# A change to a kernel

A Trainium2 kernel in raw Bass. Each change is traced through the code before it is run; then its result is given, and at the end why.

## The inputs

From the reference program:

~~~python
D_MODEL = 1024
BATCH = 1
SEQ = 256
DEPTH = 2
DEC_BATCH = 8
DEC_SEQ = 4
PAST_LEN = 1024
PAGE_SIZE = 128
HEAD_DIM = 64
MIX_W = D_MODEL
CONV_CH = MIX_W // 4
CONV_WIDTH = 31
ATTN_GROUPS = ((128, 1), (512, 4), (2048, 16))
HEADS_PER_GROUP = (MIX_W - CONV_CH) // 2 // HEAD_DIM // len(ATTN_GROUPS)
ATTN_HEADS = HEADS_PER_GROUP * len(ATTN_GROUPS)
ATTN_W = ATTN_HEADS * HEAD_DIM
ATTN_SCALE = HEAD_DIM ** -0.5
RWKV_HEADS = (MIX_W - CONV_CH - ATTN_W) // HEAD_DIM
RWKV_W = RWKV_HEADS * HEAD_DIM
LORA_DECAY = 64
LORA_AAA = 64
LORA_GATE = 128
LNX_EPS = 64e-5
ROPE_THETA = 10000.0
MEM_TOKENS = 256
XATTN_HEADS = 4
XATTN_HEAD_DIM = D_MODEL // XATTN_HEADS
D_FF = 2816
NORM_EPS = 1e-6
A_COLS = 2 * CONV_CH
B_COLS = 3 * ATTN_W
C_COLS = 3 * RWKV_W + LORA_DECAY + LORA_AAA + LORA_GATE
IN_COLS = A_COLS + B_COLS + C_COLS
F32 = jnp.float32
kernel_name = 'hymba_conv_dilated_rwkv7_macaron_step'
~~~

The reference program's inputs, by name, type and shape:

~~~text
x_prompt: float32 [1, 256, 1024]
x_sample: float32 [8, 4, 1024]
cache_conv: float32 [2, 8, 30, 256]
cache_win1_k: float32 [2, 8, 128, 2, 64]
cache_win1_v: float32 [2, 8, 128, 2, 64]
cache_win2_k: float32 [2, 8, 512, 2, 64]
cache_win2_v: float32 [2, 8, 512, 2, 64]
cache_win3_k: float32 [2, 8, 1024, 2, 64]
cache_win3_v: float32 [2, 8, 1024, 2, 64]
state_shift: float32 [2, 8, 1408]
state_wkv: float32 [2, 8, 6, 64, 64]
cache_mem_k: float32 [2, 8, 256, 4, 256]
cache_mem_v: float32 [2, 8, 256, 4, 256]
mem_prompt: float32 [1, 256, 1024]
ffn1_norm: float32 [2, 1024]
ffn1_w_gate: float32 [2, 1024, 2816]
ffn1_w_up: float32 [2, 1024, 2816]
ffn1_w_down: float32 [2, 2816, 1024]
mix_norm: float32 [2, 1024]
w_in: float32 [2, 1024, 3072]
w_out: float32 [2, 1024, 1024]
conv_w: float32 [2, 31, 256]
conv_b: float32 [2, 256]
conv_ln_g: float32 [2, 256]
conv_ln_b: float32 [2, 256]
rwkv_shift_mix: float32 [2, 1408]
rwkv_w0: float32 [2, 384]
rwkv_w_up: float32 [2, 64, 384]
rwkv_a0: float32 [2, 384]
rwkv_a_up: float32 [2, 64, 384]
rwkv_g_up: float32 [2, 128, 384]
rwkv_k_k: float32 [2, 384]
rwkv_k_a: float32 [2, 384]
rwkv_r_k: float32 [2, 6, 64]
rwkv_lnx_g: float32 [2, 384]
rwkv_lnx_b: float32 [2, 384]
xattn_norm: float32 [2, 1024]
mem_norm: float32 [2, 1024]
xattn_w_q: float32 [2, 1024, 1024]
xattn_w_kv: float32 [2, 1024, 2048]
xattn_w_o: float32 [2, 1024, 1024]
ffn2_norm: float32 [2, 1024]
ffn2_w_gate: float32 [2, 1024, 2816]
ffn2_w_up: float32 [2, 1024, 2816]
ffn2_w_down: float32 [2, 2816, 1024]
final_norm: float32 [1024]
~~~

## The kernel

This version passes the check below. Parts that the changes do not touch are left out, as marked.

~~~python
from contextlib import ExitStack
import numpy as np
import concourse.bass as bass
from concourse import mybir
F32 = mybir.dt.float32
F32R = mybir.dt.float32r
ALU = mybir.AluOpType
ACT = mybir.ActivationFunctionType
AX_X = mybir.AxisListType.X
P = 128
DEPTH, D_MODEL, D_FF = 2, 1024, 2816
TP, DEC_BATCH, DEC_SEQ = 256, 8, 4
TS = DEC_BATCH * DEC_SEQ
T = TP + TS
PAST_LEN = 1024
MEM = 256
KT = D_MODEL // P
FT = D_FF // P
HD = 64
TAPS = 31
# ... lines 21 to 28 left out
J = 3
LEVELS = (2, 4, 8, 16, 32)
HC = 2 * J * HD
CHUNKS = 7 * 32 + 8
K_BANKS = (1, 2, 3, 6, 0, 7)
V_BANKS = (6, 7, 6, 7, 0, 1, 2, 3)
LORA_AT, NORM_AT, SPREAD_AT = 11, 13, 17
# ... lines 36 to 41 stand in the diff
IN_SEQ = (10, 11, 12, 13, 14, 15, *range(10), *range(16, IN_TILES))
SLAB = 2048
NSLOT = 4
# ... lines 45 to 47 left out
PRESUM = {"ffn1": KT - 1, "mix": EARLY, "xattn": KT - 1, "ffn2": KT - 1}
# ... lines 49 to 76 left out
UNITS, NUNIT, UNIT_OF_SLAB = {}, 0, {}
# ... lines 78 to 92 left out
PAR, NPAR = {}, 0
# ... lines 94 to 99 left out
CON, NCON = {}, 0
# ... lines 101 to 105 left out
def constants():
# ... lines 107 to 142 left out
    def level(m):
        return (t // (2 * m) == s // (2 * m)) & (t % (2 * m) >= m) & (s % (2 * m) < m)
# ... lines 145 to 167 left out
    def done(self, ins, name=None):
        if ins is not self.last:
            n = 1 + self.left_out
            self.n += n
            ins.then_inc(self.sem, n)
            self.last, self.left_out = ins, 0
        if name is not None and self.recording:
            assert self.at.setdefault(name, self.n) == self.n, name
        return ins
# ... lines 177 to 188 left out
    def value(self, l, name):
        return l * self.total + (self.total + (self.known.get(name, 1) if self.known else 1))
# ... lines 191 to 194 left out
def program(nc, x_in, mem_in, stream, small, consts, conv_hist, wkv_in, copies, outs, known=None):
    (y_out, conv_out, kv_out, shift_out, wkv_p_out, wkv_s_out, memk_out, memv_out) = outs
    known = known or {}
    with ExitStack() as ctx:
# ... lines 199 to 202 left out
        banks8 = ctx.enter_context(nc.psum_tensor("bank", [P, 8, 512], F32))
        bank = [banks8[:, i, :] for i in range(8)]
# ... lines 205 to 208 left out
        h_mem = sb("h_mem", [P, 2, KT, T])
        h_at = nc.sbuf_base - 2 * KT * T * 4
        h, h_free = h_mem[:, 0], h_mem[:, 1]
        h_lo, h_hi = split_at("h_lo", [P, KT, T], h_at), split_at("h_hi", [P, KT, T], h_at + KT * T * 4)
# ... lines 213 to 228 left out
        ident, ones, heads = c("ident", P), c("ones", P), c("heads", P)
# ... lines 230 to 280 left out
        us = take(2, DEC_BATCH * (HIST + DEC_SEQ))
        a_start = top[0]
        a_p, b_p, k_p, r_p = (take(J, T) for _ in range(4))
        gz, oT = (take(J, T) for _ in range(2))
        bon = h_free[:, 0:J, :]
        turned = h_free[:, J, :]
        wend = take(J, 2 + DEC_BATCH)
        wmid1 = take(J, 1)
        mids = take(J, 2)
        shift_o = take(NC_TILES, 1 + DEC_BATCH)
        base2 = top[0]
        f = take(NC_TILES, 1 + TP + DEC_BATCH * (1 + DEC_SEQ))
        wid = 1 + TP + DEC_BATCH * (1 + DEC_SEQ)
        ld, cl, w_c, w_p, w_i = (take(J, T) for _ in range(5))
        aa, kk = (take(J, T) for _ in range(2))
        conv_s = [a[:, 0:TS * TAPS].rearrange("p (b t k) -> p b t k", t=DEC_SEQ, k=TAPS)
                  for a in (f.rearrange("p c t -> p (c t)"), h[:, 4:8, :].rearrange("p c t -> p (c t)"))]
        gates = ld[:, 0:2, :]
        xg_hi, xg_lo = (over(name, ARENA // 8 * 8 - n * KT * T, KT, T) for name, n in (("xg_hi", 2), ("xg_lo", 1)))
        k2 = xs[:, C_K:C_K + J, :]
        tmp = oT
        kk_rows = tmp[0:J * 32, 2, :]
        top[0] = base2
        blocks0 = [take(HC) for _ in range(6)]
# ... lines 305 to 308 left out
        blocks1 = [xs[:, 0:8, :].rearrange("p c t -> p (c t)")[:, i * HC:(i + 1) * HC] for i in range(6)]
        lab, tm, xm, lo, ym, corner = zip(blocks0, blocks1)
# ... lines 311 to 344 left out
        us4 = us.rearrange("p a (b t) -> p a b t", b=DEC_BATCH)
        f_p = f[:, :, 0:1 + TP]
        f_s = f[:, :, 1 + TP:].rearrange("p c (b t) -> p c b t", b=DEC_BATCH)
# ... lines 348 to 352 left out
        tensor_done, vector_done, scalar_done = sem("tensor_done"), sem("vector_done"), sem("scalar_done")
# ... lines 354 to 368 left out
        TL, VL, SL, PL = (Line(s, known.get(n)) for s, n in ((tensor_done, "t"), (vector_done, "v"), (scalar_done, "s"),
                                                             (pool_done, "p")))
# ... lines 371 to 376 left out
        def _(sp):
            first, gains = CON["turn"], PAR["conv_w"]
# ... lines 379 to 385 left out
            sp.dma_start(con[:, 0:first], consts[:, 0:first]).then_inc(start_landed, 16)
            flat = stream.rearrange("l n p c -> (l n) p c")
            for l in range(DEPTH):
                for n in range(0 if l else 1, NSLAB):
# ... lines 390 to 393 left out
                    if l == 0 and n == NSLOT + 4:
                        sp.dma_start(con[:, first:], consts[:, first:]).then_inc(con_landed, 16)
                        sp.dma_start(par_all[:, :, gains:], small[:, :, gains:]).then_inc(con_landed, 16)
                        sp.dma_start(par_all[:, 1:, 0:gains], small[:, 1:, 0:gains]).then_inc(con_landed, 16)
                    for i in PARKED_BEHIND.get(ORDER[n], ()):
                        reader = (("xattn", "ss"), ("q", "cols", KT - 1), ("q", "cols", KT - 1), ("xs", 7))[i]
                        sp.wait_ge(tensor_done, TL.value(l, reader))
# ... lines 401 to 403 left out
                    if n % 5 == 4 and n // 5 < len(copies):
                        src, dst = copies[n // 5]
                        sp.dma_start(dst[l], src[l]).then_inc(copied, 16)
# ... lines 407 to 414 left out
        def _(pool):
            n_stores = [0]
            def store(dst, src, name):
                pool.dma_start(dst, src).then_inc(stored, 16)
# ... lines 419 to 428 left out
            for l in range(DEPTH):
# ... lines 430 to 437 left out
                pool.dma_start(us4[:, :, :, 0:HIST], conv_hist[l]).then_inc(layer_landed, 16)
# ... lines 439 to 472 left out
                pool.wait_ge(vector_done, VL.value(l, "shift_out"))
                store(shift_out[l], shift_o, "shift")
                pool.wait_ge(vector_done, VL.value(l, "roped"))
                pool.wait_ge(scalar_done, SL.value(l, ("in", IN_TILES - 1)))
# ... lines 477 to 501 left out
        def next_unit(u):
            if EXTRA - NW <= u <= EXTRA:
                return u + NW + 1 if u < EXTRA else None
            return u + NW if all(not u < end <= u + NW for end in RUN_ENDS) else None
# ... lines 506 to 511 left out
                return w_more
            return w_hi[:, w_slot(l, u), :], w_lo[:, w_slot(l, u), :]
        def next_or_own(l, tag, k):
            return (l - 1, "next") if tag == "ffn1" and k < EARLY else (l, tag)
        def ffn_banks(t):
            return ((4, 5), (6, 3))[t] if t < 2 else ((t % 2) * 2, (t % 2) * 2 + 1)
        def unit_head(u):
            return u // 2
        def sample_out(a):
            return a[:, :, TP:T].rearrange("p (h a) c -> p a h c", a=2)
        def head_columns():
            return bank[4][:, 0:2 * P].rearrange("p (a h c) -> p a h c", a=2, h=4)
# ... lines 524 to 526 left out
        def _(pe):
# ... lines 528 to 533 left out
            for l in range(DEPTH):
                TL.begin_layer()
                def claim(b, released_by):
                    if free[b] is not None:
                        pe.wait_ge(*free[b])
                    free[b] = reached(l, *released_by)
# ... lines 540 to 545 left out
                def split(u, k):
                    pe.wait_ge(vector_done, VL.value(l, ("lo", u)) if u >= EARLY_UNITS else VL.value(l - 1, ("next", "lo", u)))
                    return tuple(w.rearrange("p (k c) -> p k c", k=k) for w in w_halves(l, u))
# ... lines 549 to 552 left out
                def sum_squares(tag, n=T, squares=sq):
                    first = PRESUM.get(tag, 1)
# ... lines 555 to 557 left out
                    if first > 1:
                        pe.wait_ge(pool_done, PL.value(l, (tag, "added", first - 1)))
# ... lines 560 to 563 left out
                def ffn(tag):
                    for t in range(FT):
# ... lines 566 to 568 left out
                        for b, o in ((gb, 0), (ub, 1)):
                            u = UNITS[tag] + 2 * t + o
                            hi, lo_ = split(u, KT)
                            for k in range(KT):
                                if t == 0 and o == 0:
                                    l_, tag_ = next_or_own(l, tag, k)
                                    pe.wait_ge(vector_done, VL.value(l_, (tag_, "h_lo", k)))
# ... lines 576 to 581 left out
                    for q in range(2 * FT):
# ... lines 583 to 593 left out
                            i = mm3(bank[b][:, 0:T], (hi[:, q % 2, s_], lo_[:, q % 2, s_]), (hid_hi[:, t, :], hid_lo[:, t, :]),
                                    t == 0, t == FT - 1)
                        if q % 2 == 1:
# ... lines 597 to 614 stand in the diff
                    t = IN_SEQ[n]
                    if t in (11, 13):
                        return VL, ("glu", (t - 11) // 2)
                    if n < RAW:
                        return VL, ("raw", n)
                    return SL, ("in", t)
                def project_raw(n):
                    b = IN_BANKS[n % 7]
                    claim(b, in_reader(n))
                    hi, lo_ = split(UNITS["in"] + n, KT)
                    for k in range(KT):
                        if n == 0:
                            pe.wait_ge(vector_done, VL.value(l, ("mix", "x_lo", k)))
# ... lines 628 to 635 stand in the diff
                    project_raw(n)
                project(range(RAW, LORA_AT))
                lora = par_all[:, l, PAR["lora"]:PAR["lora"] + 2 * J * P]
                pe.wait_ge(scalar_done, SL.value(l, "lo_tanh"))
                pe.wait_ge(vector_done, VL.value(l, "lo_gate"))
                for kind, rows, off, src in ((0, slice(0, 64), 0, tmp[0:64, 0, :]), (1, slice(64, P), 0, xs[64:P, C_LO, :]),
                                             (2, slice(0, P), J * P, xs[:, C_G, :])):
                    for j in range(J):
                        b = IN_BANKS[(kind * J + j) % 7]
                        claim(b, (SL, ("lora", kind, j)))
                        i = mm(bank[b][:, 0:T], lora[rows, off + j * P:off + (j + 1) * P], src, start=True, stop=True)
                        TL.done(i, ("lora", kind, j))
                project(range(LORA_AT, NORM_AT))
                claim(7, (SL, "kk_norm"))
                pe.wait_ge(scalar_done, SL.value(l, "kk_sq"))
                for j in range(J):
                    i = mm(bank[7][j * 32:(j + 1) * 32, 0:T], heads[:, HD - 16:HD + 16], w_c[:, j, :], start=True, stop=True)
                TL.done(i, "kk_ss")
                project(range(NORM_AT, SPREAD_AT))
                for j in range(J):
                    b, r_ = SPREAD_BANKS[j], slice(j * 32, (j + 1) * 32)
                    claim(b, (VL, ("kk", j)))
# ... lines 658 to 668 stand in the diff
                    return a[:, j, ct * P:(ct + 1) * P] if ct < 2 else a[:, j, TP:T]
                def hh_rows(a, hh):
                    return a[hh * HD:(hh + 1) * HD]
                pair_of = ((a_p, b_p), (b_p, a_p), (k_p, a_p), (b_p, r_p), (k_p, r_p))
                def pair(ct, kind, banks):
                    for hh in range(2):
                        claim(banks[hh], (VL, ("pair", ct, kind, hh)))
                    for j in range(J):
                        for hh in range(2):
                            i = mm(bank[banks[hh]][:, j * P:(j + 1) * P], hh_rows(tile(pair_of[kind][0], j, ct), hh),
                                   hh_rows(tile(pair_of[kind][1], j, ct), hh), start=True, stop=True)
                            if j == J - 1:
                                TL.done(i, ("pair", ct, kind, hh))
                def token_rows(ct, kind, b):
                    claim(b, (SL, ("tok", ct, kind)))
                    for j in range(J):
                        s_ = vt(j, ct) if kind == 2 else tile((b_p, k_p)[kind], j, ct)
                        i = nc.tensor.transpose(bank[b][:, j * P:(j + 1) * P], s_, ident)
                    TL.done(i, ("tok", ct, kind))
# ... lines 688 to 703 left out
                def block_products(b, lhs, rhs, halves):
                    for h6 in range(2 * J):
                        s_ = slice(h6 * HD, (h6 + 1) * HD)
                        for r_, o_ in halves:
                            i = mm(bank[b][o_, s_], lhs[r_, s_], rhs[r_, s_], start=True, stop=True)
                    return i
                top_, low_ = slice(0, HD), slice(HD, P)
                both = ((top_, top_), (low_, low_))
                def level_y(ct, m):
                    claim(4 * ct, (SL, ("y", ct, m)))
                    if m < len(LEVELS):
                        pe.wait_ge(vector_done, VL.value(l, ("lo", ct, m) if m else ("diag", ct, 0)))
                    pe.wait_ge(vector_done, VL.value(l, ("x", ct, m - 1) if m else ("x0", ct)))
                    if m < len(LEVELS):
                        i = block_products(4 * ct, lo[ct], xm[ct], both)
                    else:
                        i = block_products(4 * ct, corner[ct], xm[ct], ((low_, top_),))
                    TL.done(i, ("y", ct, m))
                def level_inc(ct, m):
                    last = m == len(LEVELS)
                    claim(4 * ct + 1, (SL, ("xfull", ct)) if last else (VL, ("x", ct, m)))
                    pe.wait_ge(scalar_done, SL.value(l, ("y", ct, m)))
                    pe.wait_ge(vector_done, VL.value(l, ("t", ct, m - 1) if m else ("t0", ct)))
                    TL.done(block_products(4 * ct + 1, tm[ct], ym[ct], both[:1] if last else both), ("xinc", ct, m))
                    if last:
                        return
                    claim(6 + ct, (VL, ("t", ct, m)))
                    TL.done(block_products(6 + ct, ym[ct], tm[ct], both[:1] if m == len(LEVELS) - 1 else both), ("tinc", ct, m))
                def right_sides(ct):
                    claim(6, (SL, ("r", ct)))
                    pe.wait_ge(scalar_done, SL.value(l, ("tok", ct, 2)))
                    pe.wait_ge(vector_done, VL.value(l, ("pair", ct, 2, 1)))
                    if ct:
# ... lines 737 to 755 left out
                def outputs_and_state(ct):
# ... lines 757 to 760 left out
                    pe.wait_ge(vector_done, VL.value(l, ("pair", ct, 4, 1)))
# ... lines 762 to 775 left out
                def turn(i6):
# ... lines 777 to 780 left out
                    else:
                        pe.wait_ge(vector_done, VL.value(l, ("raw", RAW - 1)))
# ... lines 783 to 807 stand in the diff
                outputs_and_state(0)
                token_rows(1, 0, 7)
                pair(1, 3, (2, 3))
                pair(1, 4, (0, 1))
                token_rows(1, 1, 2)
                right_sides(1)
# ... lines 814 to 860 left out
                def conv_mean(ch):
                    if ch == 0:
                        claim(2, (VL, "conv_mean"))
                        pe.wait_ge(vector_done, VL.value(l, "conv_p"))
                        pe.wait_ge(vector_done, VL.value(l, ("conv_s", 1)))
# ... lines 866 to 947 left out
                def ln_spread():
                    for j in range(J):
# ... lines 950 to 952 left out
                        r_ = slice(j * 32, (j + 1) * 32)
# ... lines 954 to 961 left out
                def scores(u):
                    hh, qt = divmod(u, 2)
                    n = (qt + 1) * P
                    r_ = slice(hh * HD, (hh + 1) * HD)
# ... lines 966 to 1217 left out
        def _(act):
# ... lines 1219 to 1222 left out
            def copy(out, in_, name=None):
                return SL.done(nc.scalar.copy(out, in_), name)
# ... lines 1225 to 1227 left out
            def next_layer(l):
                at = min(l + 1, DEPTH - 1)
                def unit(u):
# ... lines 1231 to 1233 left out
                    if l >= 0:
                        act.wait_ge(*landed(l + 1, SLAB_OF_UNIT[u][0]))
                        act.wait_ge(tensor_done, TL.value(l, ("unit", NUNIT + u - NW)))
# ... lines 1237 to 1249 left out
            for l in range(DEPTH):
                SL.begin_layer()
                def split(u):
                    if u is None:
                        return
                    act.wait_ge(*landed(l, SLAB_OF_UNIT[u][0]))
                    if u >= NW and u != EXTRA:
                        act.wait_ge(tensor_done, TL.value(l, ("unit", unit_before(u))))
                    elif l and u < NW:
                        act.wait_ge(tensor_done, TL.value(l - 1, ("unit", NUNIT + u - NW)))
                    copy(w_halves(l, u)[0], raw_unit(u), ("hi", u))
# ... lines 1261 to 1266 left out
                def ffn(tag):
                    first = UNITS[tag]
# ... lines 1269 to 1311 left out
                for k in range(KT):
                    if k in (2, 5):
                        split(UNITS["in"] + NW + 1 + (k == 5))
                    act.wait_ge(vector_done, VL.value(l, ("mix", "h", k)))
                    copy(h_hi[:, k, :], h[:, k, :], ("mix", "h_hi", k))
# ... lines 1317 to 1322 left out
                t = IN_SEQ[0]
                SL.done(fn(xs[:, t, 0:TP], f_p[:, t, 1:], ACT.Copy, scale=keep_own[:, t:t + 1]))
                SL.done(fn(bt(xs[:, t, TP:T]), f_s[:, t, :, 1:], ACT.Copy, scale=keep_own[:, t:t + 1]), ("in", t))
# ... lines 1326 to 1332 stand in the diff
                        copy(f_s[:, t, :, 1:], bt(bank[b][:, TP:T]))
                        SL.done(fn(xs[:, t, :], bank[b][:, 0:T], ACT.Copy, scale=keep_own[:, t:t + 1]), ("in", t))
                    else:
                        copy(qkv[:, t - 15, :], bank[b][:, 0:T], ("in", t))
                    split(next_unit(UNITS["in"] + n))
                for n in range(RAW, LORA_AT - 2):
                    project(n)
# ... lines 1340 to 1342 left out
                for n in range(LORA_AT - 2, LORA_AT):
                    project(n)
# ... lines 1345 to 1367 left out
                project(LORA_AT + 2)
                act.wait_ge(scalar_done, SL.value(l, "k_factor"))
                SL.done(fn(aa, aa, ACT.Copy, scale=0.5, bias=0.5), "aa")
                project(LORA_AT + 3)
                act.wait_ge(vector_done, VL.value(l, "centred"))
                SL.done(fn(w_c, cl, ACT.Exp), "w_c")
                SL.done(fn(w_i, cl, ACT.Exp, scale=-1.0), "w_i")
                project(LORA_AT + 4)
# ... lines 1376 to 1394 stand in the diff
                    copy(corner[ct][HD:P].rearrange("p (h c) -> p h c", h=2), banks8[HD:P, b:b + 2, 0:HC // 2], ("lab", ct))
                def level_y(ct, m):
                    r_ = slice(0, P) if m < len(LEVELS) else slice(0, HD)
                    act.wait_ge(tensor_done, TL.value(l, ("y", ct, m)))
                    copy(ym[ct][r_], bank[4 * ct][r_, 0:HC], ("y", ct, m))
                def heads6(a):
                    return a.rearrange("p (h c) -> p h c", h=2 * J)
                def own_blocks(ct):
                    act.wait_ge(vector_done, VL.value(l, ("x", ct, len(LEVELS) - 1)))
# ... lines 1404 to 1406 left out
                def last_block(ct):
                    act.wait_ge(tensor_done, TL.value(l, ("xinc", ct, len(LEVELS))))
                    copy(xfull[ct][0:HD, :, HD:P], heads6(bank[4 * ct + 1][0:HD, 0:HC]), ("xfull", ct))
                def right_sides(ct):
                    act.wait_ge(tensor_done, TL.value(l, ("r", ct)))
                    copy(rm, bank[6][:, 0:J * P], ("r", ct))
                def solved(ct):
                    act.wait_ge(tensor_done, TL.value(l, ("u", ct)))
                    copy(um, bank[7][:, 0:J * P], ("u", ct))
# ... lines 1416 to 1434 stand in the diff
                solved(0)
                token_rows(1, 2, 0)
                outputs(0)
                token_rows(1, 0, 7)
                token_rows(1, 1, 2)
                right_sides(1)
# ... lines 1441 to 1447 left out
                copy(tmp_s.rearrange("p (g t) -> p g t", t=DEC_SEQ), state_reads(0), "s_r0")
# ... lines 1449 to 1491 left out
                def attended(u):
                    hh, qt = divmod(u, 2)
                    act.wait_ge(tensor_done, TL.value(l, ("attn", u)))
                    r_ = slice(hh * HD, (hh + 1) * HD)
# ... lines 1496 to 1560 left out
                for hh in range(2):
                    r_ = slice(hh * HD, (hh + 1) * HD)
# ... lines 1563 to 1573 left out
                def memory_keys(t):
                    act.wait_ge(tensor_done, TL.value(l, ("k", "cols", t)))
# ... lines 1576 to 1590 left out
                def xexp(u):
                    src = bank[u // 2][:, (u % 2) * MEM:(u % 2 + 1) * MEM] if u < 8 else bank[u - 4][:, 0:MEM]
# ... lines 1593 to 1609 left out
                def sample_probs_T():
                    act.wait_ge(vector_done, VL.value(l, "pz_clear"))
                    act.wait_ge(tensor_done, TL.value(l, ("xpT", 8)))
                    for kt in range(2):
                        src = bank[6][:, kt * P:(kt + 1) * P].rearrange("p (h b t) -> p h b t", h=4, b=DEC_BATCH)
# ... lines 1615 to 1653 left out
        def _(dve):
            dve.sem_inc(vector_done, VL.tail)
            tt, ts, stt = nc.vector.tensor_tensor, nc.vector.tensor_scalar, nc.vector.scalar_tensor_tensor
            cp = nc.vector.tensor_copy
# ... lines 1658 to 1662 left out
            def next_layer(l):
                at = min(l + 1, DEPTH - 1)
                def unit(u):
# ... lines 1666 to 1680 left out
            for l in range(DEPTH):
                VL.begin_layer()
                def settle():
                    dve.wait_ge(vector_done, VL.so_far(l))
# ... lines 1685 to 1690 left out
                def split(u):
                    if u is not None:
                        dve.wait_ge(scalar_done, SL.value(l, ("hi", u)))
                        hi, lo_ = w_halves(l, u)
                        low(lo_, raw_unit(u), hi, ("lo", u))
                def normalise(tag, src, dst, rs_, n, parts=None, meanwhile=lambda k: None):
# ... lines 1697 to 1703 left out
                    for k in range(KT + 1):
# ... lines 1705 to 1707 left out
                        if k and parts:
                            dve.wait_ge(scalar_done, SL.value(l, (tag, "h_hi", k - 1)))
                            low(parts[1][:, k - 1, 0:n], dst[:, k - 1, 0:n], parts[0][:, k - 1, 0:n], (tag, "h_lo", k - 1))
                def ffn(tag):
                    first = UNITS[tag]
# ... lines 1713 to 1717 left out
                    for t in range(FT):
# ... lines 1719 to 1723 left out
                        dve.wait_ge(tensor_done, TL.value(l, (tag, "gate", t)))
# ... lines 1725 to 1782 left out
                def shifted(t):
                    dve.wait_ge(scalar_done, SL.value(l, ("in", t)))
                    D(stt(xs[:, t, 0:TP], f_p[:, t, 0:TP], pr("shift", t), xs[:, t, 0:TP], ALU.mult, ALU.add))
                    own = bt(xs[:, t, TP:T])
                    D(stt(own, f_s[:, t, :, 0:DEC_SEQ], pr("shift", t), own, ALU.mult, ALU.add), ("xs", t))
                def gate_in(ch):
                    n = 2 + 2 * ch
                    dve.wait_ge(tensor_done, TL.value(l, ("in", "cols", n)))
                    D(tt(gates[:, ch, :], bank[IN_BANKS[n]][:, 0:T], rs[:], ALU.mult), ("raw", n))
                def gated_unit(ch):
# ... lines 1793 to 1799 left out
                    D(stt(us4[:, ch, :, HIST:], bt(gates[:, ch, TP:T]), 0.5, bt(bank[b][:, TP:T]), ALU.mult, ALU.mult), ("glu", ch))
# ... lines 1801 to 1803 left out
                t = IN_SEQ[0]
                D(tt(f_p[:, t, 1:], bank[IN_BANKS[0]][:, 0:TP], rs[:, 0:TP], ALU.mult))
                D(tt(f_s[:, t, :, 1:], bt(bank[IN_BANKS[0]][:, TP:T]), bt(rs[:, TP:T]), ALU.mult), ("raw", 0))
# ... lines 1807 to 1809 left out
                dve.wait_ge(tensor_done, TL.value(l, ("in", "cols", RAW - 1)))
                D(tt(qkv[:, 0, :], bank[IN_BANKS[RAW - 1]][:, 0:T], rs[:], ALU.mult), ("raw", RAW - 1))
# ... lines 1812 to 1821 stand in the diff
                    settle()
                    D(ts(own, own, pr("conv_b", ch), None, ALU.add), ("conv_s", ch))
                fl = lambda a: a.rearrange("p j t -> p (j t)")
                def decay():
                    dve.wait_ge(scalar_done, SL.value(l, "ld"))
                    D(nc.vector.tensor_tensor_scan(fl(cl), c("scan", J * T), fl(ld), 0.0, ALU.mult, ALU.add))
                    settle()
                    for ct in range(2):
                        D(cp(mids[:, :, ct:ct + 1], cl[:, :, ct * P + 63:ct * P + 64]))
                def centre():
                    settle()
                    for ct in range(2):
                        for j in range(J):
                            D(ts(cl[:, j, ct * P:(ct + 1) * P], cl[:, j, ct * P:(ct + 1) * P], mids[:, j, ct:ct + 1], None,
                                 ALU.subtract), "centred" if (ct, j) == (1, J - 1) else None)
                def key_norms():
                    dve.wait_ge(scalar_done, SL.value(l, "kk_norm"))
                    D(ts(kk_rows, kk_rows, 1e-12, None, ALU.max))
                    settle()
                    D(nc.vector.reciprocal(kk_rows, kk_rows), "kk_rec")
                def keys():
                    for j in range(J):
                        dve.wait_ge(tensor_done, TL.value(l, ("kk_spread", j)))
                        D(stt(kk[:, j, :], xs[:, C_K + j, :], pr("k_k", j), bank[SPREAD_BANKS[j]][:, 0:T], ALU.mult, ALU.mult),
                          ("kk", j))
                    settle()
                    dve.wait_ge(scalar_done, SL.value(l, "k_factor"))
                    D(tt(k2, a_p, k2, ALU.mult))
                def bonus():
                    settle()
                    for j in range(J):
                        D(stt(oT[:, j, :], xs[:, C_R + j, :], pr("r_k", j), k2[:, j, :], ALU.mult, ALU.mult), ("rkr", j))
                def prime():
                    dve.wait_ge(scalar_done, SL.value(l, "w_p"))
                    D(stt(a_p, kk, -1.0, w_p, ALU.mult, ALU.mult))
# ... lines 1857 to 1864 stand in the diff
                    D(tt(ld, cl, ld, ALU.subtract), "before")
# ... lines 1866 to 1902 stand in the diff
                    return a.rearrange("p (j s) -> p j s", j=J)
                def pair(ct, kind, banks):
                    for hh in range(2):
                        src = j3(bank[banks[hh]][:, 0:J * P])
                        dve.wait_ge(tensor_done, TL.value(l, ("pair", ct, kind, hh)))
                        D(tt(j3((lak, lrb, lrk)[kind - 2][:, hh]), src, b3(c("strict" if kind == 2 else "upper", P)), ALU.mult),
                          ("pair", ct, kind, hh))
                def h6(a):
                    return a.rearrange("p (h s) -> p h s", h=2 * J)
                def own_blocks(b):
                    return banks8[:, b:b + 2, HC // 2:HC].rearrange("p h (j s) -> p h j s", j=J)
# ... lines 1914 to 1917 left out
                def first_level(ct):
                    b = 4 * ct
                    dve.wait_ge(tensor_done, TL.value(l, ("diag", ct, 0)))
                    D(tt(hj(tm[ct]), own_blocks(b + 2), every_head(c("level1", HD)), ALU.mult))
# ... lines 1922 to 1924 left out
                    settle()
                    D(tt(h6(xm[ct]), h6(xm[ct]), b3(c("ident64", HD), 2 * J), ALU.add), ("x0", ct))
                    D(tt(h6(tm[ct]), h6(tm[ct]), b3(c("ident64", HD), 2 * J), ALU.add), ("t0", ct))
                def low_blocks(ct, m):
                    if m == 1:
                        dve.wait_ge(scalar_done, SL.value(l, ("lab", ct)))
                    dve.wait_ge(tensor_done, TL.value(l, ("y", ct, m - 1)))
                    D(tt(h6(lo[ct]), h6(lab[ct]), b3(c("levels", HD, at=m * HD), 2 * J), ALU.mult), ("lo", ct, m))
                def level(ct, m):
                    dve.wait_ge(tensor_done, TL.value(l, ("xinc", ct, m)))
                    D(tt(xm[ct], xm[ct], bank[4 * ct + 1][:, 0:HC], ALU.add), ("x", ct, m))
                    r_ = slice(0, HD) if m == len(LEVELS) - 1 else slice(0, P)
                    dve.wait_ge(tensor_done, TL.value(l, ("tinc", ct, m)))
                    D(tt(tm[ct][r_], tm[ct][r_], bank[6 + ct][r_, 0:HC], ALU.add), ("t", ct, m))
                def state(ct):
                    dve.wait_ge(tensor_done, TL.value(l, ("o_state", ct)))
                    if ct:
                        D(tt(st, st, bank[5][:, 0:J * P], ALU.add))
                        settle()
                    for j in range(J):
                        s_ = slice(j * P, (j + 1) * P)
                        D(stt(st[:, s_], st[:, s_] if ct else bank[5][:, s_], wend[:, j, ct:ct + 1], heads, ALU.mult, ALU.mult),
                          ("state", ct) if j == J - 1 else None)
                def rope(i6):
# ... lines 1949 to 1951 left out
                    settle()
                    D(tt(qkv[:, i6, :], qkv[:, i6, :], turned, ALU.add), "roped" if i6 == 2 * G - 1 else None)
                    settle()
                def taps(first, stop):
                    for tap in range(first, stop):
                        settle()
                        for ch in range(2):
                            src = up[:, ch, tap:tap + TP]
                            if tap == POOL_TAPS:
# ... lines 1961 to 1979 stand in the diff
                state(0)
                pair(1, 3, (2, 3))
                pair(1, 4, (0, 1))
                taps(POOL_TAPS + 2, POOL_TAPS + 4)
# ... lines 1984 to 1986 left out
                def own(g, hh):
                    return qkv[hh * HD:(hh + 1) * HD, g, TP:T].rearrange("p (d e t) -> p e d t", e=2, t=DEC_SEQ)
                def query_rows():
                    dve.wait_ge(pool_done, PL.value(l, "q_clear"))
                    q6 = qbd.rearrange("p g (e d h t) -> p g e d h t", e=2, d=4, h=2)
                    for hh in range(2):
                        r_ = slice(hh * HD, (hh + 1) * HD)
# ... lines 1994 to 2062 left out
                def unit(u):
# ... lines 2064 to 2127 left out
                for t in range(KT):
                    dve.wait_ge(tensor_done, TL.value(l, ("out", "cols", t)))
# ... lines 2130 to 2138 left out
                for t in range(KT):
                    dve.wait_ge(tensor_done, TL.value(l, ("q", "cols", t)))
# ... lines 2141 to 2153 left out
                def row_max(hd):
                    src, u = two_units(hd)
# ... lines 2156 to 2159 left out
                def weigh(hd):
                    src, u = two_units(hd)
# ... lines 2162 to 2190 left out
                for t in range(KT):
                    dve.wait_ge(tensor_done, TL.value(l, ("o", "cols", t)))
# ... lines 2193 to 2208 left out
def pack_ffn(i, l, tag):
    gate, up = (i[tag + n][l].reshape(D_MODEL, FT, P) for n in ("_w_gate", "_w_up"))
    both = pack_columns(np.stack([gate, up], 2).reshape(D_MODEL, 2 * D_FF))
# ... lines 2212 to 2236 left out
def pack_small(i, l):
    c0 = in_order()[:NC_TILES * P] - 1664
    def cols(v):
# ... lines 2240 to 2248 left out
def tokens(xp, xs_):
    both = np.concatenate([xp.reshape(TP, D_MODEL), xs_.reshape(TS, D_MODEL)], 0)
# ... lines 2251 to 2272 left out
def build(nc, arrays, known):
# ... lines 2274 to 2276 left out
    for g in (1, 2, 3):
        for n in "kv":
            size = (CACHED[g - 1] - DEC_SEQ) * P
            dst = nc.dram_tensor(f"out_win{g}{n}", (DEPTH, DEC_BATCH, size), F32, kind="ExternalOutput").ap()
# ... lines 2281 to 2321 left out
~~~

## The check

Each version is built for the chip and then run in the instruction-level simulator with its race detector on. The run must end, and the outputs must be finite and agree with the reference within bounds. A version can fail by a data race, a semaphore race, a deadlock, NaN or inf, wrong values, a read of memory that it has not written, or a refusal by the build. The simulator fills memory that was never written with NaN and refuses most reads of bytes that still belong to an earlier tile.

## Change 1, to the kernel above

~~~diff
--- before.py
+++ after.py
@@ -36,6 +36,8 @@
 SPREAD_BANKS = (4, 5, 7)
 RAW = 6
 IN_BANKS = tuple((n + 4) % 7 for n in range(7))
+BONUS_BANKS = (5, 6, 7)
+FIRST_LATE, LATE_BANKS = 22, (2, 3)
 C_LO, C_G, C_K, C_R, C_V = 0, 1, 2, 5, 8
 NC_TILES = 11
 IN_TILES = 24
@@ -597,18 +599,20 @@
                             TL.done(i, ("unit", u))
                         if t == FT - 1:
                             TL.done(i, (tag, "down", half))
-                def columns(tag, first, tiles, src, src_name, banks, reader, waits_at=0):
+                def columns(tag, first, tiles, src, src_name, banks, reader, waits_at=0, part=range(KT)):
                     for t in tiles:
                         b = banks[t % len(banks)]
-                        claim(b, reader(t))
+                        if part[0] == 0:
+                            claim(b, reader(t))
                         hi, lo_ = split(first + t, KT)
-                        for k in range(KT):
+                        for k in part:
                             if t == waits_at:
                                 pe.wait_ge(*reached(l, *src_name(k)))
                             i = mm3(bank[b][:, 0:src[0].shape[2]], (hi[:, k, :], lo_[:, k, :]), (src[0][:, k, :], src[1][:, k, :]),
                                     k == 0, k == KT - 1)
-                        TL.done(i, ("unit", first + t))
-                        TL.done(i, (tag, "cols", t))
+                        if part[-1] == KT - 1:
+                            TL.done(i, ("unit", first + t))
+                            TL.done(i, (tag, "cols", t))
                 ffn("ffn1")
                 pe.wait_ge(con_landed, 48)
                 def in_reader(n):
@@ -628,8 +632,8 @@
                         i = mm3(bank[b][:, 0:T], (hi[:, k, :], lo_[:, k, :]), (xg_hi[:, k, :], xg_lo[:, k, :]), k == 0, k == KT - 1)
                     TL.done(i, ("unit", UNITS["in"] + n))
                     TL.done(i, ("in", "cols", n))
-                def project(tiles):
-                    columns("in", UNITS["in"], tiles, (h_hi, h_lo), lambda k: (VL, ("mix", "h_lo", k)), IN_BANKS, in_reader, RAW)
+                def project(tiles, banks=IN_BANKS, part=range(KT)):
+                    columns("in", UNITS["in"], tiles, (h_hi, h_lo), lambda k: (VL, ("mix", "h_lo", k)), banks, in_reader, RAW, part)
                 project_raw(0)
                 sum_squares("mix")
                 for n in range(1, RAW):
@@ -658,11 +662,11 @@
                     pe.wait_ge(vector_done, VL.value(l, "kk_rec"))
                     TL.done(mm(bank[b][:, 0:T], con[r_, CON["spread"]:CON["spread"] + P], kk_rows[r_], start=True, stop=True),
                             ("kk_spread", j))
-                project(range(SPREAD_AT, IN_TILES))
+                project(range(SPREAD_AT, FIRST_LATE - 1))
                 for j in range(J):
-                    claim(j, (SL, ("bonus", j)))
+                    claim(BONUS_BANKS[j], (SL, ("bonus", j)))
                     pe.wait_ge(vector_done, VL.value(l, ("rkr", J - 1)))
-                    TL.done(mm(bank[j][:, 0:T], heads, oT[:, j, :], start=True, stop=True), ("bonus", j))
+                    TL.done(mm(bank[BONUS_BANKS[j]][:, 0:T], heads, oT[:, j, :], start=True, stop=True), ("bonus", j))
                 def vt(j, ct):
                     return xs[:, C_V + j, ct * P:(ct + 1) * P] if ct < 2 else xs[:, C_V + j, TP:T]
                 def tile(a, j, ct):
@@ -783,25 +787,38 @@
                     i = mm(bank[b][:, 0:T], c("turn", P), qkv[:, i6, :], start=True, stop=True)
                     TL.done(i, ("turn", i6))
                 pe.wait_ge(vector_done, VL.value(l, "primed"))
-                for ct in range(2):
+                def diag_pairs(ct):
                     for kind in range(2):
                         diag_pair(ct, kind, (4 * ct + 2 - 2 * kind, 4 * ct + 3 - 2 * kind))
-                for m in range(len(LEVELS) + 1):
-                    level_y(0, m)
+                diag_pairs(0)
+                project(range(FIRST_LATE - 1, FIRST_LATE))
+                level_y(0, 0)
+                diag_pairs(1)
+                level_inc(0, 0)
+                project(range(FIRST_LATE, FIRST_LATE + 1), LATE_BANKS)
+                level_y(0, 1)
+                level_y(1, 0)
+                project(range(IN_TILES - 1, IN_TILES), LATE_BANKS, range(KT // 2))
+                level_inc(0, 1)
+                level_inc(1, 0)
+                project(range(IN_TILES - 1, IN_TILES), LATE_BANKS, range(KT // 2, KT))
+                pe.wait_ge(vector_done, VL.value(l, "k_and_r"))
+                pair(0, 2, (2, 3))
+                for m in range(1, len(LEVELS)):
+                    level_y(0, m + 1)
                     level_y(1, m)
-                    level_inc(0, m)
-                    if m == 0:
-                        pe.wait_ge(vector_done, VL.value(l, "k_and_r"))
+                    level_inc(0, m + 1)
                     if m < 3:
                         pair(0, 2 + m, (2, 3))
                     elif m == 3:
                         token_rows(0, 2, 2)
                         token_rows(0, 0, 3)
-                    elif m == 4:
+                    else:
                         token_rows(0, 1, 2)
-                    else:
-                        right_sides(0)
                     level_inc(1, m)
+                level_y(1, len(LEVELS))
+                right_sides(0)
+                level_inc(1, len(LEVELS))
                 solved(0)
                 token_rows(1, 2, 0)
                 pair(1, 2, (2, 3))
@@ -1326,7 +1343,7 @@
                 for n in (NW + 4, NW + 5):
                     split(UNITS["in"] + n)
                 def project(n):
-                    t, b = IN_SEQ[n], IN_BANKS[n % 7]
+                    t, b = IN_SEQ[n], IN_BANKS[n % 7] if n < FIRST_LATE else LATE_BANKS[n % 2]
                     act.wait_ge(tensor_done, TL.value(l, ("in", "cols", n)))
                     if t < NC_TILES:
                         copy(f_p[:, t, 1:], bank[b][:, 0:TP])
@@ -1376,19 +1393,17 @@
                 act.wait_ge(vector_done, VL.value(l, "before"))
                 SL.done(fn(w_p, ld, ACT.Exp), "w_p")
                 SL.done(fn(wmid1, mids[:, :, 1:2], ACT.Exp), "w_mid")
-                for n in range(LORA_AT + 5, IN_TILES):
+                for n in range(LORA_AT + 5, FIRST_LATE - 1):
                     project(n)
                 for j in range(J):
                     act.wait_ge(tensor_done, TL.value(l, ("bonus", j)))
-                    copy(bon[:, j, :], bank[j][:, 0:T], ("bonus", j))
+                    copy(bon[:, j, :], bank[BONUS_BANKS[j]][:, 0:T], ("bonus", j))
                 act.wait_ge(vector_done, VL.value(l, "primed"))
                 act.dma_start(wkv_s, wkv_in[l]).then_inc(wkv_landed, 16)
-                for u in range(2):
-                    split(UNITS["out"] + u)
                 def token_rows(ct, kind, b):
                     act.wait_ge(tensor_done, TL.value(l, ("tok", ct, kind)))
                     copy(toks[ct][:, kind], bank[b][:, 0:J * P], ("tok", ct, kind))
-                for ct in range(2):
+                def corners(ct):
                     b = 4 * ct + 2
                     act.wait_ge(vector_done, VL.value(l, ("diag", ct, 0)))
                     copy(lab[ct].rearrange("p (h c) -> p h c", h=2), banks8[:, b:b + 2, HC // 2:HC])
@@ -1416,19 +1431,28 @@
                 def outputs(ct):
                     act.wait_ge(tensor_done, TL.value(l, ("o_state", ct)))
                     copy(oT[:, :, ct * P:(ct + 1) * P], bank[4][:, 0:J * P].rearrange("p (j t) -> p j t", j=J), ("o", ct))
-                for m in range(len(LEVELS)):
-                    level_y(0, m)
+                corners(0)
+                project(FIRST_LATE - 1)
+                level_y(0, 0)
+                corners(1)
+                project(FIRST_LATE)
+                level_y(0, 1)
+                level_y(1, 0)
+                project(IN_TILES - 1)
+                split(UNITS["out"])
+                for m in range(1, len(LEVELS)):
+                    level_y(0, m + 1)
                     level_y(1, m)
-                    if m == 3:
+                    if m == 1:
+                        split(UNITS["out"] + 1)
+                    elif m == 3:
                         token_rows(0, 2, 2)
                         token_rows(0, 0, 3)
-                    elif m == 4:
-                        token_rows(0, 1, 2)
-                level_y(0, len(LEVELS))
                 act.wait_ge(vector_done, VL.value(l, "zeroed"))
                 own_blocks(0)
+                last_block(0)
+                token_rows(0, 1, 2)
                 level_y(1, len(LEVELS))
-                last_block(0)
                 right_sides(0)
                 own_blocks(1)
                 last_block(1)
@@ -1812,10 +1836,13 @@
                 split(UNITS["in"] + NW + 5)
                 shifted(t)
                 def conv_samples(ch):
+                    for t in range(DEC_SEQ):
+                        conv_taps(ch, t)
+                    conv_sums(ch)
+                def conv_taps(ch, t):
                     taps = par[:, PAR["conv_w"] + ch * TAPS:PAR["conv_w"] + (ch + 1) * TAPS].unsqueeze(1)
-                    settle()
-                    for t in range(DEC_SEQ):
-                        D(tt(conv_s[ch][:, :, t, :], us4[:, ch, :, t:t + TAPS], taps.to_broadcast([P, DEC_BATCH, TAPS]), ALU.mult))
+                    D(tt(conv_s[ch][:, :, t, :], us4[:, ch, :, t:t + TAPS], taps.to_broadcast([P, DEC_BATCH, TAPS]), ALU.mult))
+                def conv_sums(ch):
                     settle()
                     own = ycv[:, ch, TP:T]
                     D(nc.vector.tensor_reduce(own, conv_s[ch].rearrange("p b t k -> p (b t) k"), AX_X, ALU.add))
@@ -1857,8 +1884,9 @@
                     D(tt(b_p, kk, aa, ALU.mult))
                     settle()
                     D(tt(b_p, b_p, w_i, ALU.mult), "primed")
-                def keys_and_receptances():
+                def scaled_keys():
                     D(tt(k_p, k2, w_i, ALU.mult))
+                def receptances():
                     D(tt(r_p, xs[:, C_R:C_R + J, :], w_c, ALU.mult), "k_and_r")
                 def before():
                     settle()
@@ -1866,37 +1894,6 @@
                 def gate():
                     dve.wait_ge(scalar_done, SL.value(l, "g_tanh"))
                     D(ts(xs[:, C_G, :], tmp[:, 1, :], 0.5, 0.5, ALU.mult, ALU.add), "lo_gate")
-                for n in range(RAW, IN_TILES):
-                    t = IN_SEQ[n]
-                    if t < NC_TILES:
-                        shifted(t)
-                    split(next_unit(UNITS["in"] + n))
-                    if n == LORA_AT - 3:
-                        gate()
-                    elif n == LORA_AT:
-                        decay()
-                    elif n == LORA_AT + 1:
-                        centre()
-                    elif n == LORA_AT + 2:
-                        key_norms()
-                    elif n == LORA_AT + 3:
-                        before()
-                    elif n == SPREAD_AT - 1:
-                        keys()
-                    elif n == SPREAD_AT:
-                        bonus()
-                    elif n == SPREAD_AT + 1:
-                        prime()
-                    elif n == SPREAD_AT + 2:
-                        keys_and_receptances()
-                dve.wait_ge(scalar_done, SL.value(l, "w_mid"))
-                D(tt(wend[:, :, 0:1], w_c[:, :, P - 1:P], wmid1, ALU.mult))
-                D(cp(wend[:, :, 1:2], w_c[:, :, TP - 1:TP]))
-                D(cp(wend[:, :, 2:], w_c[:, :, TP + DEC_SEQ - 1:T:DEC_SEQ]))
-                D(cp(shift_o[:, :, 0:1], f_p[:, :, TP:TP + 1]))
-                D(cp(shift_o[:, :, 1:], f_s[:, :, :, DEC_SEQ]), "shift_out")
-                conv_samples(0)
-                settle()
                 def b3(mask, n=J):
                     return mask.unsqueeze(1).to_broadcast([mask.shape[0], n, mask.shape[1]])
                 def j3(a):
@@ -1961,19 +1958,59 @@
                                 D(ts(late_taps[:, ch], src, pr("conv_w", ch * TAPS + tap), None, ALU.mult))
                             else:
                                 D(stt(late_taps[:, ch], src, pr("conv_w", ch * TAPS + tap), late_taps[:, ch], ALU.mult, ALU.add))
-                for ct in range(2):
-                    first_level(ct)
+                for n in range(RAW, IN_TILES):
+                    t = IN_SEQ[n]
+                    if t < NC_TILES:
+                        shifted(t)
+                    split(next_unit(UNITS["in"] + n))
+                    if n == LORA_AT - 3:
+                        gate()
+                    elif n == LORA_AT:
+                        decay()
+                    elif n == LORA_AT + 1:
+                        centre()
+                    elif n == LORA_AT + 2:
+                        key_norms()
+                    elif n == LORA_AT + 3:
+                        before()
+                    elif n == SPREAD_AT - 1:
+                        keys()
+                    elif n == SPREAD_AT:
+                        bonus()
+                    elif n == SPREAD_AT + 1:
+                        prime()
+                    elif n == SPREAD_AT + 2:
+                        first_level(0)
+                    elif n == SPREAD_AT + 3:
+                        scaled_keys()
+                        first_level(1)
+                low_blocks(0, 1)
+                level(0, 0)
+                receptances()
+                low_blocks(0, 2)
+                level(0, 1)
+                low_blocks(1, 1)
+                level(1, 0)
                 for ct in range(2):
                     D(nc.vector.memset(xfull[ct][HD:P, :, 0:HD], 0.0), "zeroed" if ct else None)
-                for m in range(len(LEVELS)):
+                pair(0, 2, (2, 3))
+                for m in range(1, len(LEVELS)):
+                    if m < len(LEVELS) - 2:
+                        low_blocks(0, m + 2)
                     if m < len(LEVELS) - 1:
-                        low_blocks(0, m + 1)
-                    level(0, m)
+                        level(0, m + 1)
+                        low_blocks(1, m + 1)
                     if m < 3:
                         pair(0, 2 + m, (2, 3))
-                    if m < len(LEVELS) - 1:
-                        low_blocks(1, m + 1)
                     level(1, m)
+                    conv_taps(0, m - 1)
+                dve.wait_ge(scalar_done, SL.value(l, "w_mid"))
+                D(tt(wend[:, :, 0:1], w_c[:, :, P - 1:P], wmid1, ALU.mult))
+                D(cp(wend[:, :, 1:2], w_c[:, :, TP - 1:TP]))
+                D(cp(wend[:, :, 2:], w_c[:, :, TP + DEC_SEQ - 1:T:DEC_SEQ]))
+                D(cp(shift_o[:, :, 0:1], f_p[:, :, TP:TP + 1]))
+                D(cp(shift_o[:, :, 1:], f_s[:, :, :, DEC_SEQ]), "shift_out")
+                conv_sums(0)
                 conv_samples(1)
                 pair(1, 2, (2, 3))
                 taps(POOL_TAPS, POOL_TAPS + 2)
~~~

### Trace

1. Hunks in order.
 - Constants: `BONUS_BANKS = (5, 6, 7)`, `FIRST_LATE, LATE_BANKS = 22, (2, 3)`.
 - PE `columns`: new `part`; claim only when `part[0] == 0`, done only when `part[-1] == KT - 1`.
 - PE `project`: new `banks` and `part`.
 - PE bonus: banks 0..2 become 5..7. Only tiles 17..20 come before it.
 - PE levels: tiles 21, 22 and 23 (in halves) are woven into the level chain; chain 0 runs one level ahead of chain 1.
 - ACT: `project` picks banks, `corners(ct)` is split out, the order is changed, and the splits of `out` units move.
 - DVE: `conv_samples` is split up, `keys_and_receptances` is split up, and the n loop moves below the helpers with `first_level` inside it. `wend` and `shift_out` move after the levels.

2. Bank agreement. PE `banks[t % len(banks)]` with t = n: `IN_BANKS[n % 7]` is (n%7+4)%7. n=17 gives 0, 18 gives 1, 19 gives 2, 20 gives 3, 21 gives 4. For 22, `LATE_BANKS[0]` = 2; for 23, bank 3. ACT uses `LATE_BANKS[n % 2]` for n >= 22: 22 gives 2 and 23 gives 3. The two agree. Before each bank's reuse `claim` waits on the previous reader and records the next one.

3. Claims along PE order.
 - Bonus on 5, 6, 7: tile 15 used bank 5 (15%7=1), tile 16 bank 6, and spreads used 4, 5, 7 with reader ("kk", j). ACT copies bonus j from `bank[BONUS_BANKS[j]]`, which matches.
 - `diag_pairs(0)`: kind 0 uses (2,3), kind 1 uses (0,1). These follow tiles 19, 20 and 17, 18 with ACT readers ("in", t).
 - Tile 21 takes bank 4. Its previous user is spread 0.
 - `level_y(0,0)` claims bank 0, so the reader of diag kind 1 must be done.
 - `diag_pairs(1)`: kind 0 uses (6,7), kind 1 uses (4,5). Bank 4 waits for tile 21's ACT reader, banks 6 and 7 for the bonus copies.
 - `level_inc(0,0)`: banks 1 and 6. Bank 6 holds diag(1,0), read by `first_level(1)` on DVE and `corners(1)` on ACT.

4. ACT against PE for deadlock. ACT runs tiles ..20, bonus, primed wait, `corners(0)` (after DVE ("diag",0,0)), project(21), y(0,0), `corners(1)`, project(22), y(0,1), y(1,0), project(23). PE runs diag(0), tile 21, y(0,0), diag(1), inc(0,0), 22, y(0,1), y(1,0), 23 first half, inc(0,1), inc(1,0), 23 second half.
 - Does `corners(1)` need anything later on PE? It needs DVE ("diag",1,0), which needs diag(1). PE has issued that after y(0,0), which needs x0 from DVE `first_level(0)`. No cycle there.
 - Tile 22 on bank 2 waits for the reader of diag(0,0), `corners(0)` or the DVE reader, which is earlier on both.

5. DVE order. The loop runs n=6..23, with a `split(next_unit(UNITS["in"] + n))` at each n. `first_level(0)` is at n=19 (SPREAD_AT+2) and `first_level(1)` at n=20. The splits wait on ACT ("hi", u), and ACT issues those in its `project(n)` through `split(next_unit(UNITS["in"] + n))`.
 - At n=19 and 20, DVE waits for ACT's hi of those units. ACT's project(19) and project(20) come before bonus, so they complete.
 - `first_level(0)` at n=19 comes after prime at 18. PE waits for "primed" before diag(0), after the bonus matmuls. Those need rkr, written at n=17.
 - n=20: `split(next_unit(20))` needs ACT project(20), which needs PE tile 20, issued before the bonus. Then `first_level(1)` needs diag(1), which needs tile 21's ACT reader on bank 4. That needs PE tile 21, whose weight halves come from an earlier lo split.
 - n=21: DVE's split, if not None, needs ACT project(21), which precedes `corners(1)`. n=22: project(22) follows `corners(1)`, which needs DVE diag(1,0), done at n=20. n=23: ACT project(23) follows y(0,1) and y(1,0).

6. Is y(0,1) reachable while DVE stands in the loop at n=23? PE `level_y(0,1)` waits for `("lo", 0, 1)` and `("x", 0, 0)`. DVE produces these by `low_blocks(0, 1)` and `level(0, 0)`, placed after the whole loop. At n=23 DVE executes `split(next_unit(UNITS["in"] + 23))`. If the result is not None it waits for ACT ("hi", that unit), which ACT issues inside project(23), behind its own `level_y(0, 1)`. That would be a cycle: DVE waits for ACT hi, ACT for PE y(0,1), PE for DVE x(0,0).
 - `next_unit(u)` returns `u + NW` only if no run end lies in (u, u+NW]. RUN_ENDS is left out, but the moved ACT line shows the "out" units split explicitly: `split(UNITS["out"])` comes after project(23). A run ending at the end of "in" therefore makes the last NW tiles return None, since end = UNITS["in"]+24 lies in (u, u+NW] for u = +23.
 - The out splits by hand fit that: the first units after "in" are not produced by `next_unit`. The first `if` branch, the EXTRA window, has values not printed. So the cycle closes only if tile 23 falls in it.

7. Same question at n=22: ACT's project(22) precedes y(0,1), so that split has no cycle even when not None. It needs PE tile 22, which needs inc(0,0) issued earlier. `level_inc(0,0)` waits for ACT y(0,0), DVE t0, and the claim of bank 6, whose diag(1,0) readers come at DVE n=20 and ACT `corners(1)`. Both are reachable.

8. Level loop, chain 0 bank 6 and bank 2. PE: after the tile 23 halves, `pair(0,2,(2,3))` claims bank 2 (reader ACT in 22) and 3 (reader ACT in 23). ACT project(23) follows y(1,0), issued earlier. DVE pair(0,2) follows level(1,0) and the memsets. Between the halves of tile 23 PE touches banks 1, 6, 5 and 7, not 3, so the group on bank 3 stays whole; `start` at k=0 clears bank 3 only.
 - PE m=1: y(0,2) needs lo(0,2) and x(0,1); DVE has both before pair(0,2). y(1,1) needs lo(1,1) and x(1,0). inc(0,2) needs ACT y(0,2). pair(0,3) needs DVE's read of pair(0,2). inc(1,1) follows.
 - DVE m=1: low_blocks(0,3), level(0,2), low_blocks(1,2), pair(0,3), level(1,1). low_blocks(0,3) waits for y(0,2), and low_blocks(1,2) for y(1,1). Both are issued.
 - m=3: DVE makes no low_blocks(0,5); level(0,4), low_blocks(1,4), level(1,3). PE: y(0,4), y(1,3), inc(0,4), token_rows. m=4: PE y(0,5), y(1,4), inc(0,5), token_rows(0,1,2), inc(1,4). DVE: level(1,4).

9. ACT late levels. m=3: y(0,4), y(1,3), tok(0,2) and tok(0,0). m=4: y(0,5), y(1,4), then "zeroed", `own_blocks(0)`, `last_block(0)`, tok(0,1), y(1,5). PE's inc(0,5) needs y(0,5), is issued before the token rows, and claims bank 1 from ("x",0,4). PE y(1,5), right_sides(0), inc(1,5): ACT's y(1,5) comes before right_sides(0). The order is consistent.
 - `claim(6, (SL, ("r", 0)))` waits for ("t",0,4). inc(1,5) claims bank 5 only.

10. Overlap of scratch memory. `blocks0` begin at `base2`, and so does `f`. `f` is 11*(1+256+40)=3267 words; blocks0 take 6*384=2304 words, so they lie inside `f`. At n=19 `first_level(0)` writes `tm[0]` and `xm[0]` there, while `shift_o` is now copied from `f_p` and `f_s` after the levels.
 - `lab, tm, xm, lo, ym, corner = zip(blocks0, blocks1)` unpacks six pairs, so tm[0] is words 384..767 of `f` and xm[0] is 768..1151. `f` tile c occupies 297c..297c+296. `f_p[:, c, TP]` for c=1 is word 297+256=553, inside tm[0]; for c=3 it is 1147, inside xm[0].
 - The old code copied `shift_o` before `first_level`. The new code copies it after all levels, so the last-token rows of f tiles 0..7 read back level matrices.
 - Could lines 305 to 308 shift this? `top[0] = base2` and `blocks0 = [take(HC) ...]` are printed together, after `f = take(...)` at `base2 = top[0]`. `take` is not printed, but the reset of `top[0]` fixes the base.

11. Is the read ordered? Writes of lab and ym by ACT precede DVE's shift copy through semaphores: DVE waited for ("lab", ct) and, through PE, for ym's early levels. The last ACT write, ym[0] at y(0,5), is words 1536..1919. It covers `f_p[:, 5, 256]` = 1741. DVE reads this after level(1,4), which waits for PE tinc(1,4) or xinc(1,4), issued after inc(0,5), which waited for ACT y(0,5). So the order stands through PE.
 - corner[0] at 1920..2303 was written by `corners(0)`, waited for by lo(0,1). No race with the level matrices shows; the values are simply wrong.

12. Does `conv_taps(0, m-1)` add to this? `conv_s[0]` is `f` flattened, columns 0..TS*TAPS = 32*31 = 992. It overlaps lab[0] (0..383), tm[0] (384..767) and the start of xm[0] (768..991). In the old code `conv_samples(0)` finished before `first_level(0)`. Now the taps are written at m=1..4 as `p (b t k)`, t = m-1, spread over all 992 words.
 - At m=1 DVE writes conv_taps(0,0) after level(1,1), while chain 0 still needs tm[0] and xm[0] for `level(0, 3)` and lab[0] for `low_blocks(0, 4)`. PE's inc(0,3) reads tm[0] too. If blocks0 lie in `f`, the solve is destroyed and PE may read while DVE writes, a race.

13. A rewrite this careful about order would scarcely hit both, so the base is checked again. Lines 305 to 308 stand between `blocks0` and `blocks1`, and `a_start = top[0]` is earlier. Nothing printed re-places `blocks0` or `conv_s`, and the diff touches neither. If `take` advances upward from `top[0]`, both start at `base2`.

14. PE/DVE ordering of that first conflict. DVE conv_taps(0,0) at m=1 writes words of tm[0]. PE's `block_products(6, ym[0], tm[0])` for inc(0,2) was awaited by level(0,2), so it is over. Inc(0,3) needs ("t",0,2), already signalled, and ACT y(0,3), which hangs on PE y(0,3) needing ("lo",0,3) and ("x",0,2), both also signalled earlier.
 - PE's y(0,3) follows inc(1,1) in its queue and reads xm[0], words 768..1151. DVE's conv_taps(0,0) follows level(1,1), which waited for inc(1,1) only. PE y(0,3) and the DVE write of words 768..991 are thus concurrent, with no wait between them: a data race in the first layer.

15. Weighing. Banks and the level chains close; the n=23 split rests on unprinted RUN_ENDS but leans to None. The scratch overlap of `conv_s[0]` with `xm[0]`/`tm[0]` inside `f` is on printed lines. It is met as an unordered PE read against a DVE write before any output comparison; wrong values would come behind it. The forecast is a data race.

Verdict before the run: it fails with a data race (chance of passing: 12 in 100).

### Result

The version failed with a data race.

~~~text
RaceCondition: Single-core race (core 0)
READ(h_hi_50) without proper synchronization with prior op WRITE(h_mem) which is Activation instruction #243, but this READ is only synchronized with Activation instructions through #241.
Prior Instruction I-14780 : ACT TensorCopy wait:S[tensor_done]>=484 out=[dt.float32@h_mem_set+2304:[[4608, 128], [1, 288]]] in=[dt.float32@bank_set+2560:[[4096, 128], [1, 288]]]  update:S[scalar_done]++1
Current Instruction I-3435 :  PE Matmult wait:S[vector_done]>=1114 out=[dt.float32@bank_set+2048:[[4096, 128], [1, 288]]] in=[dt.float32r@h_hi_50_set:[[2304, 128], [1, 288]], dt.float32r@w_hi_set:[[3072, 128], [1, 128]]] start_tensor_calc=True stop_tensor_calc=False tile_size=(128, 128) tile_position=(0, 0) 
~~~

## Trying a fix

ACT #243 copies bank 5 (2560 = 5·512) into h_mem+2304. That is bonus 0 entering `bon = h_free[:, 0:J, :]`, the bytes of `h_hi[:, 0, :]`. The PE matmul starts tile 21 in bank 4 (2048) and reads them. Formerly every projection preceded the bonus; the shortened `project(range(SPREAD_AT, FIRST_LATE - 1))` set this off. Waiting alone would give tiles 21 to 23 destroyed inputs, so the bonus must follow tile 23, when banks 2 and 3 are free. The same slip recurs. `shift_o` and `conv_s[0]` meet `blocks0` inside `f` (steps 10 to 14). `receptances()` reads xs words 1440..2303, where ACT writes `ym[1]` and `corner[1]`. These reads must precede the levels. The sample taps fit in `h[:, 4:8, :]`, free after tile 23. `wend` returns early too, as `w_c` is likely reused.

~~~diff
--- before.py
+++ after.py
@@ -37,5 +37,5 @@
 RAW = 6
 IN_BANKS = tuple((n + 4) % 7 for n in range(7))
-BONUS_BANKS = (5, 6, 7)
+BONUS_BANKS = (2, 3, 2)
 FIRST_LATE, LATE_BANKS = 22, (2, 3)
 C_LO, C_G, C_K, C_R, C_V = 0, 1, 2, 5, 8
@@ -297,5 +297,5 @@
         aa, kk = (take(J, T) for _ in range(2))
         conv_s = [a[:, 0:TS * TAPS].rearrange("p (b t k) -> p b t k", t=DEC_SEQ, k=TAPS)
-                  for a in (f.rearrange("p c t -> p (c t)"), h[:, 4:8, :].rearrange("p c t -> p (c t)"))]
+                  for a in (h[:, 4:8, :].rearrange("p c t -> p (c t)"),) * 2]
         gates = ld[:, 0:2, :]
         xg_hi, xg_lo = (over(name, ARENA // 8 * 8 - n * KT * T, KT, T) for name, n in (("xg_hi", 2), ("xg_lo", 1)))
@@ -664,8 +664,4 @@
                             ("kk_spread", j))
                 project(range(SPREAD_AT, FIRST_LATE - 1))
-                for j in range(J):
-                    claim(BONUS_BANKS[j], (SL, ("bonus", j)))
-                    pe.wait_ge(vector_done, VL.value(l, ("rkr", J - 1)))
-                    TL.done(mm(bank[BONUS_BANKS[j]][:, 0:T], heads, oT[:, j, :], start=True, stop=True), ("bonus", j))
                 def vt(j, ct):
                     return xs[:, C_V + j, ct * P:(ct + 1) * P] if ct < 2 else xs[:, C_V + j, TP:T]
@@ -803,4 +799,8 @@
                 level_inc(1, 0)
                 project(range(IN_TILES - 1, IN_TILES), LATE_BANKS, range(KT // 2, KT))
+                for j in range(J):
+                    claim(BONUS_BANKS[j], (SL, ("bonus", j)))
+                    pe.wait_ge(vector_done, VL.value(l, ("rkr", J - 1)))
+                    TL.done(mm(bank[BONUS_BANKS[j]][:, 0:T], heads, oT[:, j, :], start=True, stop=True), ("bonus", j))
                 pe.wait_ge(vector_done, VL.value(l, "k_and_r"))
                 pair(0, 2, (2, 3))
@@ -1396,7 +1396,4 @@
                 for n in range(LORA_AT + 5, FIRST_LATE - 1):
                     project(n)
-                for j in range(J):
-                    act.wait_ge(tensor_done, TL.value(l, ("bonus", j)))
-                    copy(bon[:, j, :], bank[BONUS_BANKS[j]][:, 0:T], ("bonus", j))
                 act.wait_ge(vector_done, VL.value(l, "primed"))
                 act.dma_start(wkv_s, wkv_in[l]).then_inc(wkv_landed, 16)
@@ -1440,4 +1437,7 @@
                 level_y(1, 0)
                 project(IN_TILES - 1)
+                for j in range(J):
+                    act.wait_ge(tensor_done, TL.value(l, ("bonus", j)))
+                    copy(bon[:, j, :], bank[BONUS_BANKS[j]][:, 0:T], ("bonus", j))
                 split(UNITS["out"])
                 for m in range(1, len(LEVELS)):
@@ -1981,11 +1981,19 @@
                         prime()
                     elif n == SPREAD_AT + 2:
+                        dve.wait_ge(scalar_done, SL.value(l, "w_mid"))
+                        D(tt(wend[:, :, 0:1], w_c[:, :, P - 1:P], wmid1, ALU.mult))
+                        D(cp(wend[:, :, 1:2], w_c[:, :, TP - 1:TP]))
+                        D(cp(wend[:, :, 2:], w_c[:, :, TP + DEC_SEQ - 1:T:DEC_SEQ]))
+                        D(cp(shift_o[:, :, 0:1], f_p[:, :, TP:TP + 1]))
+                        D(cp(shift_o[:, :, 1:], f_s[:, :, :, DEC_SEQ]), "shift_out")
+                        settle()
                         first_level(0)
                     elif n == SPREAD_AT + 3:
                         scaled_keys()
+                        receptances()
+                        settle()
                         first_level(1)
                 low_blocks(0, 1)
                 level(0, 0)
-                receptances()
                 low_blocks(0, 2)
                 level(0, 1)
@@ -2005,10 +2013,4 @@
                     level(1, m)
                     conv_taps(0, m - 1)
-                dve.wait_ge(scalar_done, SL.value(l, "w_mid"))
-                D(tt(wend[:, :, 0:1], w_c[:, :, P - 1:P], wmid1, ALU.mult))
-                D(cp(wend[:, :, 1:2], w_c[:, :, TP - 1:TP]))
-                D(cp(wend[:, :, 2:], w_c[:, :, TP + DEC_SEQ - 1:T:DEC_SEQ]))
-                D(cp(shift_o[:, :, 0:1], f_p[:, :, TP:TP + 1]))
-                D(cp(shift_o[:, :, 1:], f_s[:, :, :, DEC_SEQ]), "shift_out")
                 conv_sums(0)
                 conv_samples(1)
~~~

The bonus matmuls follow tile 23 in PE order and ACT waits for them, so no copy reaches `h_hi` early. Bank 2 serves bonus 0 and 2 through `claim`, and ACT can drain it. DVE's taps follow PE's `pair(0, 2)`, hence the last `h_lo` read. `shift_o`, `wend` and `r_p` are taken before their sources are overwritten. What remains is left-out scratch placement, an unseen user of `h[:, 4:8, :]`, and a weight-split cycle that RUN_ENDS decides. Chance of passing: 70 in 100.

The patched version passed the check.

The pass confirms that the bonus copies no longer meet a projection's read; the patched version was not run on a chip. It cures the fault and keeps the late tiles and `conv_taps` woven in, giving up the early bonus and the late `wend`, `shift_o` and `receptances()`. "These reads must precede the levels" is too wide: `receptances()` need only precede `first_level(1)`. The move of `wend` rests on left-out lines; no hunk was tested alone.

## Why change 1 failed

The copy's wait on `("bonus", j)` used to cover every `h_hi` read as well, because all projections stood before the bonus in PE order and matmuls complete in program order, as the Trainium skill's TensorE page states. A chip would be harmed: the skill's overview calls unsynchronised engine access to the same memory a real hazard, and a late projection could take bonus values for `h_hi`.

The trace in hindsight. The forecast was right in kind but rested on another cause, step 14's `conv_s[0]` against `xm[0]`. Step 3 checked the bonus banks and not the destination `bon`. Step 15, "is met as an unordered PE read against a DVE write before any output comparison", is false for the first fault: the write is ACT's. Step 10, "f tiles 0..7", should be 0..6: tile 7's last-token column is 2079+256 = 2335, past 2303. Step 14, "the DVE write of words 768..991", is too wide: t = 0 reaches only 768..774 and 868..898 there. The scratch overlaps in `f` follow from printed lines if the left-out `take` counts upward from `top[0]`, and no run showed them alone. The trace also passed over `blocks1` in `xs`, whose last words `receptances()` still had to read. Step 6 left a cycle open on `RUN_ENDS`; the patched version keeps that order and ended, so the cycle does not close.

To carry over. When projections are moved behind an operation that used to follow all of them, compare that operation's destination, aliases included, with the operands the late projections still read, and not only the PSUM banks.
